# A change to a kernel

A Trainium2 kernel in raw Bass. Each change is traced through the code before it is run; then its result is given, and at the end why.

## The inputs

From the reference program:

~~~python
D_MODEL = 2048
BATCH = 1
SEQ = 256
DEPTH = 1
MIX_WIDTH = D_MODEL
DIFF_WIDTH = MIX_WIDTH // 2
MLA_WIDTH = MIX_WIDTH - DIFF_WIDTH
DIFF_HEAD_DIM = 64
DIFF_V_DIM = 2 * DIFF_HEAD_DIM
DIFF_HEADS = DIFF_WIDTH // DIFF_V_DIM
DIFF_ROT_DIM = DIFF_HEAD_DIM // 4
ROPE_THETA = 500000.0
LAMBDA_INIT_STD = 0.1
MLA_V_DIM = 128
MLA_HEADS = MLA_WIDTH // MLA_V_DIM
MLA_NOPE_DIM = 128
MLA_ROPE_DIM = 64
MLA_ROPE_THETA = 10000.0
Q_LORA_RANK = D_MODEL // 4
KV_LORA_RANK = D_MODEL // 8
D_FF = 4 * D_MODEL
Q_BLOCK = 128
NORM_EPS = 1e-6
N_MOD = 6
DIFF_Q_COLS = DIFF_HEADS * 2 * DIFF_HEAD_DIM
DIFF_K_COLS = DIFF_HEADS * 2 * DIFF_HEAD_DIM
DIFF_V_COLS = DIFF_HEADS * DIFF_V_DIM
IN_COLS = DIFF_Q_COLS + DIFF_K_COLS + DIFF_V_COLS + Q_LORA_RANK + KV_LORA_RANK + MLA_ROPE_DIM
HEAD_DIM = 128
MOBA_HEADS = 8
MOBA_BLOCK = 256
MOBA_TOPK = 3
DSA_HEADS = 8
IDX_HEADS = 16
IDX_DIM = 64
DSA_TOPK_MAX = 256
D_FF_2 = 4 * D_MODEL
ROPE_THETA_2 = 10000.0
Q_CHUNK = 32
RMS_EPS = 1e-6
def setup_inputs(seed=0):
    out = dict(first_inputs(seed))
    for name, value in second_inputs(seed + 1).items():
        if name != "x":
            out[name + "_2"] = value
    return out
def setup_inputs(seed=0):
    import zlib
    import numpy as np
    out = dict(_drawn_inputs(seed))
    spreads = {}
    factors = {'g_norm_mix': 5.476,
     'lambda_q1': 3.966,
     'lambda_k1': 5.527,
     'lambda_q2': 8.0,
     'lambda_k2': 8.0,
     'g_diff_sub': 4.765,
     'g_q_a': 8.0,
     'g_kv_a': 6.742,
     'g_norm_ffn': 2.827,
     'g_pre_mix_2': 2.905,
     'g_post_mix_2': 16.339,
     'g_pre_ffn_2': 49.662,
     'g_post_ffn_2': 89.151}
    for name, (base, spread) in spreads.items():
        noise = np.random.default_rng([zlib.crc32(name.encode()), seed]).standard_normal(out[name].shape)
        drawn = base * np.exp(spread * noise) if base else spread * noise
        out[name] = __import__('jax').numpy.asarray(drawn.astype(out[name].dtype))
    for name, factor in factors.items():
        out[name] = (out[name] * factor).astype(out[name].dtype)
    return out
~~~

## The kernel

This version passes the check below. Parts that the changes do not touch are left out, as marked.

~~~python
from contextlib import ExitStack
import numpy as np
import concourse.bass as bass
from concourse import mybir
ALU = mybir.AluOpType
ACT = mybir.ActivationFunctionType
AX = mybir.AxisListType
F32 = mybir.dt.float32
F32R = mybir.dt.float32r
I32 = mybir.dt.int32
P = 128
D = 2048
S = 256
QT = S // P
KT = D // P
EPS = 1e-6
HEADS = 8
# ... lines 18 to 30 left out
CK = 2
NC = 512
CHUNK = CK * NC
FULL, HALF = KT // CK, KT // CK // 2
RAW, SPLIT = 4, 4
# ... lines 36 to 41 stand in the diff
              ("qb", 4, 4 * (Q_RANK // P // CK)), ("kvb", 4, 4), ("out1", 8, 4 * FULL), ("ff1", 8 * QUARTERS, 8 * FULL * QUARTERS),
# ... lines 43 to 45 left out
    first, chunk, group = {}, 0, 0
    for name, groups, chunks in phases:
        first[name] = (chunk, group)
        chunk, group = chunk + chunks, group + groups
# ... lines 50 to 52 left out
    def turn(dim, half, width=P):
        m = np.zeros((P, P), np.float32)
        for j in range(P):
            r = j % dim
            if r < half:
                m[j + half, j] = -1.0
            elif r < 2 * half:
                m[j - half, j] = 1.0
        return m
# ... lines 62 to 73 left out
    rows = lambda m: np.concatenate([m[t * P:(t + 1) * P] for t in range(QT)], 1)
# ... lines 75 to 80 left out
    at, n = {}, 0
    for name, m in parts:
        at[name] = (n, n + m.shape[1])
# ... lines 84 to 89 left out
VEC, _n = {}, 0
for _rows in VEC_ROWS:
    for _name, _k in _rows:
        VEC[_name] = _n
        _n += _k
VECS = _n
# ... lines 96 to 98 left out
def build(nc, A, out, at):
    first = plan()
# ... lines 101 to 104 left out
    w_ada = [flat("w_ada"), flat("w_ada_2")]
# ... lines 106 to 109 left out
    with ctx:
        def sb(name, shape, dt=F32):
            return ctx.enter_context(nc.sbuf_tensor(name, shape, dt))
        def sem(name):
            return ctx.enter_context(nc.semaphore(name))
        xT = sb("xT", [P, KT, S])
        acts = sb("acts", [P, KT, 2 * S], F32R)
        sb("weights_shift", [P, 16])
        raw = [sb(f"raw{i}", [P, CHUNK]) for i in range(RAW)]
        hi = [sb(f"hi{i}", [P, CHUNK], F32R) for i in range(SPLIT)]
        lo = [sb(f"lo{i}", [P, CHUNK], F32R) for i in range(SPLIT)]
        ada_ring = [sb(f"ada_ring{i}", [P, D // ADA]) for i in range(ADA)]
        cross = sb("cross", [P, 4, S])
        consts = sb("consts_sb", [P, at["inv_d"][1]])
        vecs = sb("vecs", [P, VECS])
        mods = sb("mods", [P, 2 * N_MOD * KT])
        silu = sb("silu", [P, 3 * KT])
        cols = sb("cols", [P, 8, KT])
# ... lines 128 to 130 left out
        tables = sb("tables", [P, 4, S])
        wi = sb("wi", [P, QT, IDX_HEADS])
        top8 = sb("top8", [P, QT, 8])
        work = sb("work", [P, 7, 4 * S])
        with nc.sbuf_tensor("proj", [P, 56, S], F32) as proj:
# ... lines 136 to 138 left out
        ps = ctx.enter_context(nc.psum_tensor("ps", [P, 8, 512], F32))
        def const(name):
            a, b = at[name]
            return consts[:, a:b]
        ident, ones = const("ident"), const("ones")
# ... lines 144 to 146 left out
        ada_acc = lambda a: work[:, 2 * a:2 * a + 2, :].rearrange("p a n -> p (a n)")
        rstd = work[:, 6, 0:S]
        rstd2 = work[:, 6, S:2 * S]
# ... lines 150 to 157 stand in the diff
        stat_rows = work[:, 6, S:2 * S]
        head_root, head_mean, head_tmp = (work[:, 6, k * HEADS * QT:(k + 1) * HEADS * QT] for k in range(3))
# ... lines 160 to 163 left out
        pos_f = cross[0:1, 1, :]
# ... lines 165 to 170 stand in the diff
        start_ring = [proj[:, 16 + 8 * k:24 + 8 * k, :].rearrange("p t n -> p (t n)") for k in range(START)]
        DQ, DK, DV, QL, KL, KPE, VM, QN, QR, KN = 0, 8, 16, 24, 28, 52, 24, 32, 40, 44
        MQ, MK, MV, SQ, SK, SV, QI = 0, 8, 16, 24, 32, 40, 48
        GATE = (48, 52, 8, 12, 16, 20, 32, 36)
        vtok = lambda tile: proj[:, tile:tile + 8, :].rearrange("p (t a) n -> p t (a n)", t=QT)
# ... lines 176 to 181 left out
        hi_ready, lo_ready, weights_used = sem("hi_ready"), sem("lo_ready"), sem("weights_used")
# ... lines 183 to 185 left out
        ada_used, acc_cleared, seg_reduced, mod_ready = (sem(n) for n in ("ada_used", "acc_cleared", "seg_reduced", "mod_ready"))
        wide_ready, rows_summed, rows_copied = sem("wide_ready"), sem("rows_summed"), sem("rows_copied")
        SUMMED = {seg: k + 1 for k, seg in enumerate((4, 5, 6, 7, 8, 9, 10, 11))}
# ... lines 189 to 192 left out
        SUM_ROWS = {seg: v if seg in (9, 10, 11) else v.rearrange("p a n -> p (a n)") for seg, v in SUM_ROWS.items()}
# ... lines 194 to 200 stand in the diff
            sem(n) for n in ("pos_ready", "pos_spread", "pos_copied", "pool_step", "angle_ready", "sin_ready"))
        x_turned, x_ready = sem("x_turned"), sem("x_ready")
        dve_link = sem("dve_link")
# ... lines 204 to 209 stand in the diff
        x_updated = sem("x_updated")
        shift_step, shift_roped = sem("shift_step"), sem("shift_roped")
        turned, rope_step, roped, scored, masked, row_max, neg_max, exp_done, inv_sum, second_scaled, probs_ready = (
            sem(n) for n in ("turned", "rope_step", "roped", "scored", "masked", "row_max", "neg_max", "exp_done",
                             "inv_sum", "second_scaled", "probs_ready"))
        p_turned, pT_ready, pv_done, o_stored = (sem(n) for n in ("p_turned", "pT_ready", "pv_done", "o_stored"))
        dn_sq, dn_sum, dn_diagonal, dn_spread, dn_normed, dn_hi = (
            sem(n) for n in ("dn_sq", "dn_sum", "dn_diagonal", "dn_spread", "dn_normed", "dn_hi"))
        o_hi, o_split = sem("o_hi"), sem("o_split")
        wi_turned, wi_copied, ix_scored, ix_relu, ix_summed = (
# ... lines 220 to 225 stand in the diff
        KINDS = {"diff": (0, 4), "mla": (4, 2), "moba": (6, 2), "dsa": (8, 2)}
# ... lines 227 to 254 left out
        for name, tiles in NORMS:
            adds0[name] = count
# ... lines 257 to 262 stand in the diff
        for name, tiles in NORMS:
# ... lines 264 to 272 left out
        def _(sp):
# ... lines 274 to 283 left out
            for k, name in enumerate(("lambda_q1", "lambda_k1", "lambda_q2", "lambda_k2")):
# ... lines 285 to 315 stand in the diff
                    sp.wait_ge(ada_used, ADA * (4 * KT - 1))
                elif m < 4:
                    sp.wait_ge(scored, 8)
                elif m < 6:
                    sp.wait_ge(pv_done, 4)
# ... lines 321 to 324 left out
            def slot(n, width=NC):
                return raw[n % RAW][:, 0:CK * width].rearrange("p (t n) -> p t n", n=width)
            def groups(n0, d, w, col, per, t0=0):
                for u in range(2):
                    for c in range(per):
                        n = n0 + u * per + c
                        chunk(n, d, (slot(n), w[:, bass.ds(t0 + CK * c, CK), bass.ds(col + u * NC, NC)]))
            def loop(phase, w, col, pairs, per=FULL):
                n0 = first[phase][0]
# ... lines 334 to 341 stand in the diff
                chunk(n, 0, (slot(n), w[:, CK * c:CK * c + CK, 6 * NC:7 * NC]))
            for c in range(FULL):
                n = first["kvlat"][0] + c
                rows = w[:, CK * c:CK * c + CK, 7 * NC:7 * NC + 320]
# ... lines 346 to 392 left out
        def _(pool):
# ... lines 394 to 405 left out
            def link(ins):
                step[0] += 1
                ins.then_inc(pool_step, 1)
                pool.wait_ge(pool_step, step[0])
# ... lines 410 to 433 left out
# ... lines 434 to 440 stand in the diff
                    nc.gpsimd.memset(y[:, :, :], 0.0).then_inc(y_cleared, 1)
# ... lines 442 to 448 stand in the diff
        def _(act):
            def split_chunk(n, d=0):
                if n >= END:
                    return
                act.wait_ge(raw_landed[n % RAW], landed(n) + d * (16 // RAW))
                if n >= SPLIT:
                    act.wait_ge(weights_used, n - SPLIT + 1 + d)
                nc.scalar.activation(hi[n % SPLIT][:, :], raw[n % RAW][:, :], ACT.Copy).then_inc(hi_ready, 1)
            def group(n, g, per=FULL, d=0, dg=0, kind="plain", up=0, dup=0, tile=None, batches={}, after={}):
# ... lines 458 to 513 left out
            def norm_split(name, tile0=0, shift=None, tmp=norm_tmp):
                for q, (a, b) in enumerate(pieces_of(name)):
                    act.wait_ge(normed, split0[name] + q + 1)
                    if shift is None:
                        nc.scalar.activation(acts[:, tile0 + a:tile0 + b, 0:S], tmp[:, a:b, :], ACT.Copy).then_inc(n_hi, 1)
                    else:
                        for t in range(a, b):
                            last = nc.scalar.activation(acts[:, tile0 + t, 0:S], norm_tmp[:, t, :], ACT.Identity,
                                                        bias=mods[:, shift * KT + t:shift * KT + t + 1])
                        last.then_inc(n_hi, 1)
# ... lines 524 to 528 left out
            for t in range(QT):
                for q in range(4):
                    act.wait_ge(x_turned, 4 * t + q + 1)
                    nc.scalar.activation(xT[:, 4 * q:4 * q + 4, t * P:(t + 1) * P],
                                         ps[:, 4 * t + q, :].rearrange("p (j n) -> p j n", n=P), ACT.Copy).then_inc(x_ready, 1)
# ... lines 534 to 555 stand in the diff
# ... lines 556 to 567 left out
            def diff_step(i, extra={}):
                def at_1():
                    if i > 0:
                        diff_store(i - 1)
                    diff_exp(i, 0)
                hooks = {1: at_1, 4: lambda: diff_exp(i, 1), 5: lambda: diff_pT_copy(i, 0), 7: lambda: diff_pT_copy(i, 1)}
                hooks.update(extra)
                return hooks
            def copy_sums(*segs):
                for seg in segs:
                    act.wait_ge(rows_summed, SUMMED[seg])
                    nc.scalar.activation(SUM_ROWS[seg], ps[:, SUM_BANK[seg], :], ACT.Copy).then_inc(rows_copied, 1)
            def query_latent():
# ... lines 581 to 588 stand in the diff
# ... lines 589 to 661 left out
# ... lines 662 to 668 stand in the diff
# ... lines 669 to 686 left out
            feed_forward("ff1", 0, "final", xT)
# ... lines 688 to 694 stand in the diff
# ... lines 695 to 726 left out
            for q in range(4):
                act.wait_ge(x_updated, 4 + q + 1)
# ... lines 729 to 735 stand in the diff
# ... lines 736 to 741 left out
        def _(dve):
            links = [0]
            V = nc.vector
            def link(ins):
                links[0] += 1
                ins.then_inc(dve_link, 1)
                dve.wait_ge(dve_link, links[0])
            def split_chunk(n, d=0):
                if n >= END:
                    return
                dve.wait_ge(hi_ready, n + 1 + d)
                V.tensor_tensor(lo[n % SPLIT][:, :], raw[n % RAW][:, :], hi[n % SPLIT][:, :].bitcast(F32), ALU.subtract)\
                    .then_inc(lo_ready, 1)
            def ada(u, n, place, d=0, dcol=None):
# ... lines 756 to 759 left out
                dve.wait_ge(ada_used, ADA * (n - 1) + u + 1 + d * ADA)
# ... lines 761 to 779 stand in the diff
                    split_chunk(n + c + SPLIT, d)
# ... lines 781 to 790 left out
            def plain(dst):
                def run(left):
                    V.tensor_copy(dst, left).then_inc(group_out, 1)
                return run
            def values(dst):
                def run(left):
                    V.tensor_copy(dst, left.rearrange("p (t j) n -> p t (j n)", t=QT)).then_inc(group_out, 1)
                return run
# ... lines 799 to 889 left out
            def scale_cols(k, g, seg):
                link(V.scalar_tensor_tensor(cols[:, k, :], mods[:, seg * KT:(seg + 1) * KT], 1.0, vecs[:, VEC[g]:VEC[g] + KT],
                                            ALU.add, ALU.mult))
                return lambda t: cols[:, k, t:t + 1]
# ... lines 894 to 896 left out
            def rope(x, cos, sin, bank=4):
                k, n = ropes[0], x.shape[1]
                ropes[0] += 1
                rot = ps[:, bank:bank + (n + 1) // 2, :].rearrange("p b (j n) -> p (b j) n", n=S)[:, 0:n, :]
                dve.wait_ge(turned, k + 1)
                V.tensor_tensor(cross[:, 0:n, :], rot, spread(sin, n), ALU.mult).then_inc(rope_step, 1)
                V.tensor_tensor(x, x, spread(cos, n), ALU.mult).then_inc(rope_step, 1)
                dve.wait_ge(rope_step, 2 * k + 2)
                V.tensor_tensor(x, x, cross[:, 0:n, :], ALU.add).then_inc(roped, 1)
                dve.wait_ge(roped, k + 1)
# ... lines 907 to 941 left out
# ... lines 942 to 957 stand in the diff
# ... lines 958 to 974 left out
            def diff_step(i, extra={}):
                def at_3():
                    if 3 in extra:
                        extra[3]()
                    diff_max(i, 1)
                hooks = {c: f for c, f in extra.items() if c != 3}
                hooks.update({0: lambda: diff_max(i, 0), 2: lambda: diff_probs(i, 0), 3: at_3, 5: lambda: diff_probs(i, 1)})
                return hooks
            def rope_keys(h):
                return lambda: rope(proj[:, DK + 4 + 2 * h:DK + 6 + 2 * h, :], cos_d, sin_d, 7)
# ... lines 985 to 992 stand in the diff
            group(*first["kvlat"], tiles=3, out=kv_latent, after=diff_step(3, {
# ... lines 994 to 1115 left out
                mla_max(1, 0)
# ... lines 1117 to 1123 stand in the diff
            for p, (g, q, c) in enumerate(OUT1):
# ... lines 1125 to 1129 left out
                if p == out1_last[g]:
                    dve.wait_ge(weights_used, n0 + p + 1)
                    residual(range(4 * q, 4 * q + 4), 2)(out_banks(g0 + g))
# ... lines 1133 to 1139 stand in the diff
                with dve.Fori(0, 2) as i:
# ... lines 1141 to 1161 left out
            def middle_segments():
# ... lines 1163 to 1169 stand in the diff
                V.memset(pair_wide[:, :, 0:16], 1.0)
# ... lines 1171 to 1292 left out
            squared_groups("o2", "post", 0, lambda q: [(10 * KT + 8 + (0, 3, 5)[q] + k, 4, 0) for k in range((3, 2, 2)[q])] if q < 3 else (),
                           lambda q: plain(y[:, 4 * q:4 * q + 4, :]), output_after)
# ... lines 1295 to 1301 stand in the diff
            spread_root(tok(0))
            dve.wait_ge(rs_spread, spreads[0])
            norm_split("preffn", xT, scale, lambda t: mod(9, t), ps[:, 5, S:2 * S])
            dve.wait_ge(acts_ready, split_done["preffn"])
# ... lines 1306 to 1311 left out
# ... lines 1312 to 1318 stand in the diff
# ... lines 1319 to 1326 left out
        def _(pe):
# ... lines 1328 to 1331 left out
            def product(h, l, right, out, start, stop):
                M(out, h, right[:, 0:S], start=start, stop=False)
                M(out, h, right[:, S:2 * S], start=False, stop=False)
                return M(out, l, right[:, 0:S], start=False, stop=stop)
            def group(n, g, per=FULL, d=0, dg=0, src=acts, tile0=0, width=NC, places=(0, 1, 2, 3), fresh=None, middle=None, batches={},
# ... lines 1337 to 1339 left out
                for c in range(per):
# ... lines 1341 to 1352 left out
                    last.then_inc(weights_used, 1)
                    if middle is not None and c == MIDDLE:
                        middle()
                    if c in batches:
# ... lines 1357 to 1364 stand in the diff
                for t in range(QT):
# ... lines 1366 to 1370 left out
            def value_group(n, g, middle=None, batches={}, pairs=False, after={}):
                free(g)
                for c in range(FULL):
# ... lines 1374 to 1380 left out
                    last.then_inc(weights_used, 1)
                    if middle is not None and c == MIDDLE:
                        middle()
                    if c in batches:
# ... lines 1385 to 1392 stand in the diff
                    for u in range(2):
                        group(n0 + u * per, g0 + u, per, i * (2 * per), i * 2, tile0=tile0, fresh=fresh if u == 0 else None)
            turns = [0]
            def turn(matrix, x, g, bank=4):
                k, n = turns[0], x.shape[1]
                turns[0] += 1
                if k > 0:
                    pe.wait_ge(roped, k)
                pe.wait_ge(group_out, g + 1)
                for b in range(0, n, 2):
# ... lines 1403 to 1423 stand in the diff
                    last.then_inc(seg_reduced, 1)
            def spread_sum(name, bank=4):
                tiles = norm_tiles[name]
                if tiles > 4:
                    pe.wait_ge(sq_added, adds0[name] + tiles // 4 - 1)
                else:
                    pe.wait_ge(sq_ready, piece0[name] + 1)
                tiles = min(tiles, 4)
                for j in range(tiles):
                    last = M(ps[:, bank, 0:S], ones, sq_sum[:, j, :], start=j == 0, stop=j == tiles - 1)
                last.then_inc(sum_spread, 1)
# ... lines 1435 to 1449 left out
            for t in range(QT):
                for q in range(4):
                    for j in range(4):
                        last = nc.tensor.transpose(ps[:, 4 * t + q, j * P:(j + 1) * P], xtok()[:, t, (4 * q + j) * P:(4 * q + j + 1) * P], ident)
# ... lines 1454 to 1490 stand in the diff
# ... lines 1491 to 1531 left out
# ... lines 1532 to 1552 stand in the diff
                    pe.wait_ge(dn_sq, h + 1)
                    for c in range(HEADS * QT // 2):
                        at = h * HEADS * QT // 2 + c
                        last = M(ps[:, 4, at:at + 1], work[:, h, c * P:(c + 1) * P], ones[:, 0:1], start=True, stop=True)
                last.then_inc(dn_sum, 1)
            def rows_3():
# ... lines 1559 to 1565 stand in the diff
# ... lines 1566 to 1571 left out
                group(n0 + 2 * u, g0 + u, 2, tile0=8, width=384, places=(0, 1, 2), fresh={0: (acts_ready, split0["qlat"] + 1)} if u == 0 else None,
                      after={c: hooks[2 * u + c] for c in range(2) if 2 * u + c in hooks})
# ... lines 1574 to 1669 left out
            def step_scores(i, t):
                if i == 0:
# ... lines 1672 to 1682 stand in the diff
# ... lines 1683 to 1823 left out
    table, at = constants()
# ... lines 1825 to 1833 left out
~~~

## The check

Each version is built for the chip and then run in the instruction-level simulator with its race detector on. The run must end, and the outputs must be finite and agree with the reference within bounds. A version can fail by a data race, a semaphore race, a deadlock, NaN or inf, wrong values, a read of memory that it has not written, or a refusal by the build. The simulator fills memory that was never written with NaN and refuses most reads of bytes that still belong to an earlier tile.

## Change 1, to the kernel above

~~~diff
--- before.py
+++ after.py
@@ -36,6 +36,9 @@
 MIDDLE = 4
 START = 4
 ADA = 2
+OPEN = 3
+BLOCKS = 4
+PAIRS, EARLY = 3, 2
 N_MOD = 6
 def plan():
     phases = [("qk1", 4, 4 * FULL), ("v1", 2, 2 * FULL), ("qlat", 1, FULL), ("kvlat", 1, FULL),
@@ -150,8 +153,10 @@
         root_tmp = work[:, 6, 2 * S:3 * S]
         silu_wide = work[:, 2, 0:32 * KT].rearrange("p (k n) -> p k n", n=32)
         mod_rows = work[:, 2, NC:2 * NC]
+        block_rows = [work[:, 3, 0:NC], mod_rows]
         diff_pT = work[:, 5, :].rearrange("p (k j n) -> p k j n", k=QT, j=2)
-        pair_tiles = [[ada_ring[0][:, :], ada_ring[1][:, :]], [work[:, 0, :], work[:, 1, :]]]
+        pair_tiles = [[ada_ring[0][:, :], ada_ring[1][:, :]], [work[:, 0, :], work[:, 1, :]],
+                      [proj[:, 36 + 4 * u:40 + 4 * u, :].rearrange("p t n -> p (t n)") for u in range(2)]]
         tok = lambda k: work[:, 6, QT * k:QT * k + QT]
         diagonal = work[:, 6, 2 * S:3 * S].rearrange("p (t n) -> p t n", t=QT)
         pair_wide = work[:, 2, 0:32 * KT].rearrange("p (k n) -> p k n", n=32)
@@ -165,6 +170,7 @@
         pos = work[:, 4, 0:S]
         ang = [work[:, 4, (1 + k) * S:(2 + k) * S] for k in range(3)]
         norm_tmp, kv_norm_tmp = proj[:, 32:48, :], proj[:, 30:32, :]
+        block_tmp = [proj[:, 48 + 4 * i:52 + 4 * i, :] for i in range(2)]
         sq_sum, sq_piece = proj[:, 48:52, :], [proj[:, 52:56, :], cross]
         stat_piece = [sq_sum, cross[:, :, :], sq_piece[0], sq_sum]
         stat_cols = ps[:, 4, S:S + 2 * QT]
@@ -194,7 +200,7 @@
         scale_tiles = ([ada_ring[u][:, :] for u in range(2)]
                       + [proj[:, 8 + 4 * k:12 + 4 * k, :].rearrange("p t n -> p (t n)") for k in range(4)])
         scale_landed = [sem(f"scale_landed{i}") for i in range(6)]
-        pair_landed = [sem(f"pair_landed{i}") for i in range(2)]
+        pair_landed = [sem(f"pair_landed{i}") for i in range(PAIRS)]
         vecs_turned, vecs_ready, silu_exp = (sem(n) for n in ("vecs_turned", "vecs_ready", "silu_exp"))
         lam_exp_in, lam_exp, lam_row, lam_spread, lam_ready = (sem(n) for n in ("lam_exp_in", "lam_exp", "lam_row", "lam_spread", "lam_ready"))
         pos_ready, pos_spread, pos_copied, pool_step, angle_ready, sin_ready = (
@@ -204,6 +210,7 @@
         sq_ready, sq_added, sum_spread, normed, n_hi, acts_ready = (
             sem(n) for n in ("sq_ready", "sq_added", "sum_spread", "normed", "n_hi", "acts_ready"))
         mean_ready, root_taken = sem("mean_ready"), sem("root_taken")
+        rows_block, turned_block, mods_block = sem("rows_block"), sem("turned_block"), sem("mods_block")
         y_cleared = sem("y_cleared")
         stat_copied = sem("stat_copied")
         stat_ready, stat_read, rs_diagonal, rs_spread = (sem(n) for n in ("stat_ready", "stat_read", "rs_diagonal", "rs_spread"))
@@ -220,6 +227,10 @@
             sem(n) for n in ("wi_turned", "wi_copied", "ix_scored", "ix_relu", "ix_summed"))
         y_turned, y_copied = sem("y_turned"), sem("y_copied")
         PARTS = {first[p][0] + c: k for p, k in (("kvlat", 2), ("qb", 4), ("ki2", 2)) for c in range(FULL)}
+        FIRST = OPEN * FULL
+        PER_BLOCK = FIRST // BLOCKS
+        block_chunks = [(c, g) for c in range(FULL // BLOCKS) for g in range(OPEN)]
+        pair_after = {FIRST + 5 * p // 4: p for p in range(2 * KT)}
         def landed(n):
             return 16 * sum(PARTS.get(m, 1) for m in range(n % RAW, n + 1, RAW))
         PLACE = (0, 2, 1, 3)
@@ -257,6 +268,8 @@
             count += {"mix": 3}.get(name, 0)
         def pieces_of(name):
             tiles = norm_tiles[name]
+            if name == "mix":
+                return [(t, t + 2) for t in range(0, KT, 2)]
             return [(0, 2), (2, 4), (4, 8), (8, 12), (12, 16)] if tiles == KT else [(0, tiles)]
         norm_tiles = dict(NORMS)
         split0, count = {}, 0
@@ -285,31 +298,27 @@
                 load(lam_rows[0:1, k * DIFF_DH:(k + 1) * DIFF_DH], A[name])
             load(pos_i, A["positions"])
             sp.dma_start(xtok(), A["x"][0].rearrange("(t p) d -> p t d", p=P)).then_inc(x_landed, 16)
-            def start_tile(u, n, seg, row):
-                if n is not None:
-                    sp.wait_ge(ada_used, n)
-                sp.dma_start(start_ring[u], w_ada[0][row, seg * D:(seg + 1) * D]).then_inc(start_landed[u], 16)
-            for u in range(START):
-                start_tile(u, None, 0, slice(u * P, (u + 1) * P))
-            for s in range(2):
-                with sp.Fori(0, KT // START - (s == 0)) as i:
-                    for u in range(START):
-                        k = START * (s == 0) + u
-                        start_tile(u, i * (START * ADA) + ADA * (KT * s + k - START + 1), s, bass.ds(i * (START * P) + k * P, P))
+            def start_tile(n):
+                b, s, m = n // 8, 1 - n % 8 // 4, n % 4
+                if n >= START:
+                    sp.wait_ge(ada_used, ADA * (n - START + 1))
+                rows = w_ada[0][4 * P * m:4 * P * (m + 1), s * D + b * NC:s * D + (b + 1) * NC]
+                sp.dma_start(start_ring[n % START].rearrange("p (t n) -> p t n", n=NC), rows.rearrange("(t p) n -> p t n", p=P))\
+                    .then_inc(start_landed[n % START], 16)
             def chunk(n, d, *parts):
                 if n >= RAW:
                     sp.wait_ge(lo_ready, n - RAW + 1 + d)
                 for dst, src in parts:
                     sp.dma_start(dst, src).then_inc(raw_landed[n % RAW], 16)
-                if n % 2 and 0 <= (n - 3) // 2 < 2 * KT:
-                    ada_pair((n - 3) // 2)
+                if n - 1 in pair_after and pair_after[n - 1] >= EARLY:
+                    ada_pair(pair_after[n - 1])
             def ada_pair(p):
-                if p >= 2:
-                    sp.wait_ge(ada_used, ADA * (2 * KT + p - 1))
+                if p >= PAIRS - 1:
+                    sp.wait_ge(ada_used, ADA * (2 * KT + p - PAIRS + 1))
                 seg, k, half = 2 + p // KT, p % KT, D // ADA
                 for u in range(2):
-                    sp.dma_start(pair_tiles[p % 2][u], w_ada[0][k * P:(k + 1) * P, seg * D + u * half:seg * D + (u + 1) * half])\
-                        .then_inc(pair_landed[p % 2], 16)
+                    sp.dma_start(pair_tiles[p % PAIRS][u], w_ada[0][k * P:(k + 1) * P, seg * D + u * half:seg * D + (u + 1) * half])\
+                        .then_inc(pair_landed[p % PAIRS], 16)
             def scale_half(m):
                 k, u, half = m // 2, m % 2, D // ADA
                 if m < 2:
@@ -334,8 +343,19 @@
                 with sp.Fori(0, pairs) as i:
                     groups(n0, i * (2 * per), w, i * (2 * NC) + col, per)
             w = tiled["w_in"]
-            for pair in range(2):
-                groups(2 * FULL * pair, 0, w, 2 * pair * NC, FULL)
+            for b in range(BLOCKS):
+                for n in range(8 * b + (2 if b else 0), 8 * b + 8):
+                    start_tile(n)
+                for j, (c, g) in enumerate(block_chunks):
+                    n, k = PER_BLOCK * b + j, 4 * b + CK * c
+                    if j >= RAW and b + 1 < BLOCKS:
+                        start_tile(8 * (b + 1) + j - RAW)
+                    chunk(n, 0, (slot(n), w[:, k:k + CK, g * NC:(g + 1) * NC]))
+            for p in range(EARLY):
+                ada_pair(p)
+            for c in range(FULL):
+                n = FIRST + c
+                chunk(n, 0, (slot(n), w[:, CK * c:CK * c + CK, OPEN * NC:(OPEN + 1) * NC]))
             groups(first["v1"][0], 0, w, 4 * NC, FULL)
             for c in range(FULL):
                 n = first["qlat"][0] + c
@@ -434,7 +454,7 @@
             nc.gpsimd.memset(ang[2], 0.0).then_inc(angle_ready, 1)
             for s in range(5, 2 * N_MOD):
                 if s == 5:
-                    pool.wait_ge(seg_reduced, 5)
+                    pool.wait_ge(seg_reduced, 3)
                     for a in range(3):
                         nc.gpsimd.memset(ada_acc(a), 0.0).then_inc(acc_cleared, 1)
                     pool.wait_ge(ada_used, ADA * KT * 5)
@@ -442,7 +462,7 @@
                 if s == 11:
                     pool.wait_ge(x_updated, 8)
                     nc.gpsimd.memset(y[:, :, :], 0.0).then_inc(y_cleared, 1)
-                    pool.wait_ge(seg_reduced, 11)
+                    pool.wait_ge(seg_reduced, 9)
                     nc.gpsimd.memset(ada_acc(0), 0.0).then_inc(acc_cleared, 1)
                 segment(KT * s, w_ada[s // N_MOD], s % N_MOD)
         @block.scalar
@@ -534,22 +554,37 @@
             act.wait_ge(x_ready, 4 * QT)
             for q in range(4):
                 square("mix", q, xT)
-            act.wait_ge(angle_ready, 1)
-            nc.scalar.activation(tables[:, :, :], tables[:, :, :], ACT.Sin).then_inc(sin_ready, 1)
             norm_root()
             def copy_rows(seg):
                 act.wait_ge(ada_used, ADA * KT * (seg + 1))
-                if seg:
-                    act.wait_ge(seg_reduced, seg)
-                nc.scalar.activation(mod_rows, ps[:, min(5 + seg, 6), :], ACT.Copy).then_inc(rows_copied, 1)
-            copy_rows(0)
-            for n in range(SPLIT):
-                split_chunk(n)
-            copy_rows(1)
-            act.wait_ge(mod_ready, 2)
-            norm_split("mix", shift=0)
-            for g in range(4):
-                group(FULL * g, g)
+                act.wait_ge(turned_block, 2 * BLOCKS) if seg == 2 else act.wait_ge(seg_reduced, seg - 2)
+                nc.scalar.activation(mod_rows, ps[:, 6, :], ACT.Copy).then_inc(rows_copied, 1)
+            def copy_block(i):
+                act.wait_ge(ada_used, ADA * START * (i + 1))
+                if i >= 2:
+                    act.wait_ge(turned_block, i - 1)
+                nc.scalar.activation(block_rows[i % 2], ps[:, 6 + i % 2, :], ACT.Copy).then_inc(rows_block, 1)
+            def block_hi(b, c):
+                act.wait_ge(normed, split0["mix"] + 2 * b + c + 1)
+                for t in range(CK * c, CK * c + CK):
+                    k = 4 * b + t
+                    last = nc.scalar.activation(acts[:, k, 0:S], block_tmp[b % 2][:, t, :], ACT.Identity, bias=mods[:, k:k + 1])
+                last.then_inc(n_hi, 1)
+            for b in range(BLOCKS):
+                copy_block(2 * b)
+                copy_block(2 * b + 1)
+                for j in range(2):
+                    split_chunk(PER_BLOCK * b + j)
+                act.wait_ge(mods_block, 2 * b + 2)
+                for c in range(FULL // BLOCKS):
+                    block_hi(b, c)
+                for j in range(2, PER_BLOCK):
+                    split_chunk(PER_BLOCK * b + j)
+            for j in range(SPLIT):
+                split_chunk(FIRST + j)
+            act.wait_ge(angle_ready, 1)
+            nc.scalar.activation(tables[:, :, :], tables[:, :, :], ACT.Sin).then_inc(sin_ready, 1)
+            group(FIRST, OPEN)
             def diff_exp(i, t):
                 act.wait_ge(neg_max, 2 * i + t + 1)
                 s = ps[:, 4:6, :].rearrange("p b (j n) -> p (b j) n", n=S)
@@ -581,8 +616,8 @@
                 act.wait_ge(group_out, first["kvlat"][1])
                 square("qlat", 0, proj[:, QL:QL + 4, :])
             n0, g0 = first["v1"]
-            group(n0, g0, after=diff_step(0, {0: lambda: copy_rows(2)}))
-            group(n0 + FULL, g0 + 1, after=diff_step(1))
+            group(n0, g0, after=diff_step(0))
+            group(n0 + FULL, g0 + 1, after=diff_step(1, {3: lambda: copy_rows(2)}))
             group(*first["qlat"], after=diff_step(2))
             group(*first["kvlat"], after=diff_step(3, {0: query_latent, 3: norm_root, 6: lambda: norm_split("qlat", 8)}))
             def key_latent():
@@ -662,7 +697,7 @@
             output_square(3)
             copy_stats("ffn")
             root(tok(0), tok(1))
-            act.wait_ge(mod_ready, 5)
+            act.wait_ge(mod_ready, 3)
             norm_split("ffn", shift=3)
             def feed_forward(phase, up0, name, src):
                 n0, g0 = first[phase]
@@ -688,7 +723,7 @@
             copy_stats("final")
             root(tok(0), tok(1))
             root(tok(3), tok(1))
-            act.wait_ge(mod_ready, 8)
+            act.wait_ge(mod_ready, 6)
             norm_split("premix", shift=6)
             n0, g0 = first["qk2a"]
             for g in range(4):
@@ -729,7 +764,7 @@
                 piece_square("preffn", q, xT)
             copy_stats("preffn")
             root(tok(0), tok(1))
-            act.wait_ge(mod_ready, 11)
+            act.wait_ge(mod_ready, 9)
             norm_split("preffn", shift=9)
             feed_forward("ff2", 4 * QUARTERS, "postffn", y)
             copy_stats("postffn")
@@ -761,19 +796,15 @@
                 V.scalar_tensor_tensor(part, ada_ring[u][:, :].unsqueeze(1), col, part, ALU.mult, ALU.add).then_inc(ada_used, 1)
             def clear(k, acc, reduced=0):
                 if reduced:
-                    dve.wait_ge(seg_reduced, reduced)
+                    dve.wait_ge(seg_reduced, reduced - 2)
                 V.memset(ada_acc(acc), 0.0).then_inc(acc_cleared, 1)
                 dve.wait_ge(acc_cleared, k - 4)
             def finish_row(seg):
-                dve.wait_ge(seg_reduced, seg + 1)
+                dve.wait_ge(seg_reduced, seg - 1)
                 b = VEC["b_ada"] + seg * KT
                 V.tensor_tensor(mods[:, seg * KT:(seg + 1) * KT].rearrange("p (j c) -> p j c", c=4),
                                 ps[:, TURN_BANK.get(seg, 7), :].rearrange("p (c j n) -> p n j c", c=4, j=4)[:, 0],
                                 vecs[:, b:b + KT].rearrange("p (j c) -> p j c", c=4), ALU.add).then_inc(mod_ready, 1)
-            def finish(seg):
-                dve.wait_ge(seg_reduced, seg + 1)
-                b = VEC["b_ada"] + seg * KT
-                V.tensor_tensor(mods[:, seg * KT:(seg + 1) * KT], ps[:, 5 + seg % 3, 0:KT], vecs[:, b:b + KT], ALU.add).then_inc(mod_ready, 1)
             def group(n, g, per=FULL, d=0, dg=0, tiles=4, adas=(), out=None, middle=None, batches={}, after={}):
                 halves = ADA * len(adas)
                 for c in range(per):
@@ -942,16 +973,48 @@
             for q in range(4):
                 add_squares("mix", q)
             root("mix")
-            finish_row(0)
-            for n in range(SPLIT):
-                split_chunk(n)
-            finish_row(1)
-            dve.wait_ge(mod_ready, 2)
-            norm_split("mix", xT, scale_cols(0, "g_norm_mix", 1), lambda t: mod(0, t), rstd)
+            def finish_block(i):
+                b, s = i // 2, 1 - i % 2
+                at = s * KT + 4 * b
+                dve.wait_ge(turned_block, i + 1)
+                ins = V.tensor_tensor(mods[:, at:at + 4], ps[:, 6 + i % 2, 0:4], vecs[:, VEC["b_ada"] + at:VEC["b_ada"] + at + 4], ALU.add)
+                ins.then_inc(mods_block, 1)
+                dve.wait_ge(mods_block, i + 1)
+            def block_normed(b, c):
+                for t in range(CK * c, CK * c + CK):
+                    k = 4 * b + t
+                    last = V.scalar_tensor_tensor(block_tmp[b % 2][:, t, :], xT[:, k, :], cols[:, 0, k:k + 1], rstd, ALU.mult, ALU.mult)
+                last.then_inc(normed, 1)
+            def block_low(b, c):
+                dve.wait_ge(n_hi, split0["mix"] + 2 * b + c + 1)
+                for t in range(CK * c, CK * c + CK):
+                    k = 4 * b + t
+                    last = V.scalar_tensor_tensor(acts[:, k, S:2 * S], block_tmp[b % 2][:, t, :], mod(0, k),
+                                                  acts[:, k, 0:S].bitcast(F32), ALU.add, ALU.subtract)
+                last.then_inc(acts_ready, 1)
+            for b in range(BLOCKS):
+                n0 = PER_BLOCK * b
+                finish_block(2 * b)
+                at = slice(4 * b, 4 * b + 4)
+                link(V.scalar_tensor_tensor(cols[:, 0, at], mods[:, KT + 4 * b:KT + 4 * b + 4], 1.0,
+                                            vecs[:, VEC["g_norm_mix"] + 4 * b:VEC["g_norm_mix"] + 4 * b + 4], ALU.add, ALU.mult))
+                for c in range(FULL // BLOCKS):
+                    block_normed(b, c)
+                finish_block(2 * b + 1)
+                split_chunk(n0)
+                block_low(b, 0)
+                split_chunk(n0 + 1)
+                block_low(b, 1)
+                for j in range(2, PER_BLOCK):
+                    split_chunk(n0 + j)
+            split_chunk(FIRST)
+            for g in range(OPEN):
+                split_chunk(FIRST + g + 1)
+                dve.wait_ge(weights_used, FIRST - OPEN + g + 1)
+                plain(proj[:, DQ + 4 * g:DQ + 4 * g + 4, :])(ps[:, 2 * g:2 * g + 2, :].rearrange("p b (j n) -> p (b j) n", n=S))
             dve.wait_ge(sin_ready, 1)
-            for g in range(4):
-                group(FULL * g, g, out=plain(proj[:, DQ + 4 * g:DQ + 4 * g + 4, :]),
-                      middle=g and (lambda: rope(proj[:, DQ + 4 * g - 4:DQ + 4 * g, :], cos_d, sin_d)) or None)
+            group(FIRST, OPEN, out=plain(proj[:, DQ + 4 * OPEN:DQ + 4 * OPEN + 4, :]),
+                  after={2 * g + 2: lambda g=g: rope(proj[:, DQ + 4 * g:DQ + 4 * g + 4, :], cos_d, sin_d) for g in range(OPEN)})
             def diff_max(i, t):
                 dve.wait_ge(scored, 2 * i + t + 1)
                 s = ps[:, 4:6, :].rearrange("p b (j n) -> p (b j) n", n=S)
@@ -985,8 +1048,8 @@
             dve.wait_ge(lam_ready, 1)
             n0, g0 = first["v1"]
             group(n0, g0, out=values(vtok(DV)[:, :, 0:NC]), after=diff_step(0, {1: rope_keys(0), 3: rope_keys(1)}))
-            group(n0 + FULL, g0 + 1, out=values(vtok(DV)[:, :, NC:2 * NC]), after=diff_step(1, {3: lambda: finish_row(2)}))
-            group(*first["qlat"], out=plain(proj[:, QL:QL + 4, :]), after=diff_step(2))
+            group(n0 + FULL, g0 + 1, out=values(vtok(DV)[:, :, NC:2 * NC]), after=diff_step(1))
+            group(*first["qlat"], out=plain(proj[:, QL:QL + 4, :]), after=diff_step(2, {3: lambda: finish_row(2)}))
             def kv_latent(left):
                 V.tensor_copy(proj[:, KL:KL + 2, :], left[:, 0:2, :])
                 V.tensor_copy(proj[:, KPE, :], left[:, 2, :]).then_inc(group_out, 1)
@@ -1117,7 +1180,7 @@
             hooks = {2: lambda: mla_probs(0, 0), 3: lambda: mla_probs(0, 1), 7: first_low, 9: lambda: mla_probs(1, 0),
                      10: lambda: mla_max(1, 1), 11: lambda: mla_probs(1, 1), 14: lambda: mla_low(1)}
             def third_sum():
-                dve.wait_ge(mod_ready, 5)
+                dve.wait_ge(mod_ready, 3)
                 ffn_scale.append(scale_cols(1, "g_norm_ffn", 4))
             ffn_scale = []
             hooks.update({29: lambda: finish_row(4), 30: third_sum})
@@ -1133,7 +1196,7 @@
             dve.wait_ge(stat_ready, stat_at["ffn"] + 1)
             inverse_root(stat_cols[:, 0:QT], 1.0 / D, tok(0), tok(1), tok(2))
             spread_root(tok(0))
-            dve.wait_ge(mod_ready, 5)
+            dve.wait_ge(mod_ready, 3)
             dve.wait_ge(rs_spread, 1)
             norm_split("ffn", xT, ffn_scale[0], lambda t: mod(3, t), ps[:, 5, 0:S])
             def up_groups(n, g, k, dn=0, dg=0, dk=0, adas=lambda i, u: ()):
@@ -1163,7 +1226,7 @@
                 for seg in (5, 6, 7):
                     finish_row(seg)
                 clear(8, 0, 6)
-                dve.wait_ge(mod_ready, 8)
+                dve.wait_ge(mod_ready, 6)
                 premix.append(scale_cols(2, "g_pre_mix_2", 7))
                 link(V.tensor_tensor(cols[:, 2, :], cols[:, 2, :], vecs[:, VEC["g_final"]:VEC["g_final"] + KT], ALU.mult))
                 g_final = vecs[:, VEC["g_final"]:VEC["g_final"] + KT].unsqueeze(2).to_broadcast([P, KT, 16])
@@ -1295,7 +1358,7 @@
             scale_piece("post", g0 + 3, 3, 3)
             post("post", 5)
             finish_row(10)
-            dve.wait_ge(mod_ready, 11)
+            dve.wait_ge(mod_ready, 9)
             scale = scale_cols(4, "g_pre_ffn_2", 10)
             dve.wait_ge(stat_ready, stat_at["preffn"] + 1)
             inverse_root(stat_cols[:, 0:QT], 1.0 / D, tok(0), tok(1), tok(2))
@@ -1312,7 +1375,7 @@
             up_groups(n0 + 8 * FULL * e, g0 + 8 * e, 4 * QUARTERS + 4 * e, adas=lambda i, u: [(11 * KT + 12 + u, 0, i * 2, i * 2)])
             def last_segment():
                 finish_row(11)
-                dve.wait_ge(mod_ready, 12)
+                dve.wait_ge(mod_ready, 10)
                 post_cols("g_post_ffn_2", 11, 5)
             def down_after(q):
                 hooks = {4: lambda: scale_piece("postffn", g0 + 8 * e + 4 + q - 1, q - 1, 5)} if q else {}
@@ -1357,8 +1420,8 @@
                         index_batch(batches[c])
                     if c in after:
                         after[c]()
-                    if pairs and c % 2:
-                        pair((n + c) // 2)
+                    if pairs and n + c in pair_after:
+                        pair(pair_after[n + c])
             def normed_pieces(name):
                 return {a: (acts_ready, split0[name] + q + 1) for q, (a, b) in enumerate(pieces_of(name))}
             def value_product(out, k, hw, lw, start, stop):
@@ -1385,8 +1448,8 @@
                         index_batch(batches[c])
                     if c in after:
                         after[c]()
-                    if pairs and c % 2:
-                        pair((n + c) // 2)
+                    if pairs and n + c in pair_after:
+                        pair(pair_after[n + c])
             def loop(phase, pairs, per=FULL, tile0=0, fresh=None):
                 n0, g0 = first[phase]
                 with pe.Fori(0, pairs) as i:
@@ -1403,21 +1466,14 @@
                     m = min(2, n - b)
                     last = M(ps[:, bank + b // 2, 0:m * S], const(matrix), x[:, b:b + m, :], start=True, stop=True)
                 last.then_inc(turned, 1)
-            def reduce_segment(seg, acc):
-                pe.wait_ge(ada_used, ADA * KT * (seg + 1))
-                if seg >= 3:
-                    pe.wait_ge(mod_ready, seg - 2)
-                for t in range(KT):
-                    last = M(ps[:, 5 + seg % 3, t:t + 1], ada_acc(acc)[:, t * P:(t + 1) * P], ones[:, 0:1], start=True, stop=True)
-                last.then_inc(seg_reduced, 1)
             def sum_rows(seg, acc):
                 pe.wait_ge(ada_used, ADA * KT * (seg + 1))
                 for j in range(4):
                     last = M(ps[32 * j:32 * j + 32, SUM_BANK[seg], :], ones[:, 0:32], ada_acc(acc)[:, j * NC:(j + 1) * NC], start=True, stop=True)
                 last.then_inc(rows_summed, 1)
             def turn_sums(*segs):
-                pe.wait_ge(rows_copied, 4 + SUMMED[segs[-1]])
-                pe.wait_ge(mod_ready, segs[0])
+                pe.wait_ge(rows_copied, 2 + SUMMED[segs[-1]])
+                pe.wait_ge(mod_ready, segs[0] - 2)
                 for seg in segs:
                     for c in range(4):
                         last = nc.tensor.transpose(ps[:, TURN_BANK[seg], c * P:(c + 1) * P], SUM_ROWS[seg][:, c * P:(c + 1) * P], ident)
@@ -1454,37 +1510,70 @@
                     last.then_inc(x_turned, 1)
             pe.wait_ge(x_ready, 4 * QT)
             pe.wait_ge(wide_ready, 1)
-            for s in range(2):
-                for k in range(KT):
-                    n = KT * s + k
-                    pe.wait_ge(start_landed[n % START], 16 * (n // START + 1))
+            def start_tile(n):
+                i, m = n // START, n % START
+                pe.wait_ge(start_landed[m], 16 * (i + 1))
+                if m == 0 and i >= 2:
+                    pe.wait_ge(mods_block, i - 1)
+                for j in range(4):
+                    last = M(ps[32 * j:32 * j + 32, 6 + i % 2, :], silu_wide[:, 4 * m + j, :], start_ring[m][:, j * NC:(j + 1) * NC],
+                             start=m == 0, stop=m == START - 1)
+                last.then_inc(ada_used, ADA)
+            def turn_block(i):
+                pe.wait_ge(rows_block, i + 1)
+                for c in range(4):
+                    last = M(ps[:, 6 + i % 2, c:c + 1], block_rows[i % 2][:, c * P:(c + 1) * P], const("pick")[:, 0:1],
+                             start=c == 0, stop=c == 3)
+                last.then_inc(turned_block, 1)
+            def start_chunk(n):
+                b, (c, g) = n // PER_BLOCK, block_chunks[n % PER_BLOCK]
+                if g == 0:
+                    pe.wait_ge(acts_ready, split0["mix"] + 2 * b + c + 1)
+                pe.wait_ge(lo_ready, n + 1)
+                h = hi[n % SPLIT][:, :].rearrange("p (t n) -> p t n", n=NC)
+                l = lo[n % SPLIT][:, :].rearrange("p (t n) -> p t n", n=NC)
+                for t in range(CK):
+                    k = 4 * b + CK * c + t
                     for j in range(4):
-                        last = M(ps[32 * j:32 * j + 32, 5 + s, :], silu_wide[:, k, :], start_ring[n % START][:, j * NC:(j + 1) * NC],
-                                 start=k == 0, stop=k == KT - 1)
-                    last.then_inc(ada_used, ADA)
-                if s == 0:
-                    spread_sum("mix")
+                        js = slice(j * P, (j + 1) * P)
+                        last = product(h[:, t, js], l[:, t, js], acts[:, k, :], ps[:, 2 * g + j // 2, (j % 2) * S:(j % 2 + 1) * S],
+                                       k == 0 and j % 2 == 0, k == KT - 1 and j % 2 == 1)
+                last.then_inc(weights_used, 1)
+            for m in range(START):
+                start_tile(m)
+            spread_sum("mix")
+            turn_block(0)
+            for m in range(START):
+                start_tile(START + m)
+            turn_block(1)
+            for b in range(BLOCKS):
+                for j in range(PER_BLOCK):
+                    start_chunk(PER_BLOCK * b + j)
+                    if j >= 2 and b + 1 < BLOCKS:
+                        start_tile(8 * (b + 1) + j - 2)
+                if b + 1 < BLOCKS:
+                    start_tile(8 * (b + 1) + 4)
+                    turn_block(2 * b + 2)
+                    for m in range(5, 8):
+                        start_tile(8 * (b + 1) + m)
+                    turn_block(2 * b + 3)
             def turn_rows(seg):
-                pe.wait_ge(rows_copied, seg + 1)
-                if seg:
-                    pe.wait_ge(mod_ready, seg)
+                pe.wait_ge(rows_copied, seg - 1)
+                pe.wait_ge(mods_block, 2 * BLOCKS) if seg == 2 else pe.wait_ge(mod_ready, seg - 2)
                 for c in range(4):
                     last = nc.tensor.transpose(ps[:, 7, c * P:(c + 1) * P], mod_rows[:, c * P:(c + 1) * P], ident)
                 last.then_inc(seg_reduced, 1)
             def pair(p):
                 seg, k = 2 + p // KT, p % KT
-                pe.wait_ge(pair_landed[p % 2], 32 * (p // 2 + 1))
+                pe.wait_ge(pair_landed[p % PAIRS], 32 * (p // PAIRS + 1))
                 if k == 0:
-                    pe.wait_ge(rows_copied, seg)
+                    pe.wait_ge(mods_block, 2 * BLOCKS) if seg == 2 else pe.wait_ge(rows_copied, seg - 2)
                 for j in range(4):
                     last = M(ps[32 * j:32 * j + 32, 6, :], silu_wide[:, k, :],
-                             pair_tiles[p % 2][j // 2][:, (j % 2) * NC:(j % 2 + 1) * NC], start=k == 0, stop=k == KT - 1)
+                             pair_tiles[p % PAIRS][j // 2][:, (j % 2) * NC:(j % 2 + 1) * NC], start=k == 0, stop=k == KT - 1)
                 last.then_inc(ada_used, ADA)
-            turn_rows(0)
-            turn_rows(1)
-            for g in range(4):
-                group(FULL * g, g, pairs=True, fresh=normed_pieces("mix") if g == 0 else None,
-                      middle=g and (lambda: turn("turn_diff", proj[:, DQ + 4 * g - 4:DQ + 4 * g, :], g - 1)) or None)
+            group(FIRST, OPEN, pairs=True,
+                  after={2 * g + 1: lambda g=g: turn("turn_diff", proj[:, DQ + 4 * g:DQ + 4 * g + 4, :], OPEN - 1) for g in range(OPEN)})
             def diff_scores(i, t):
                 if t == 0:
                     pe.wait_ge(roped, 3 if i < 2 else 5)
@@ -1532,21 +1621,21 @@
             def turn_keys(h):
                 return lambda: turn("turn_diff", proj[:, DK + 4 + 2 * h:DK + 6 + 2 * h, :], first["v1"][1] - 1, 7)
             def rows_2():
-                pe.wait_ge(o_stored, 1)
+                pe.wait_ge(o_stored, 2)
                 turn_rows(2)
             def query_sum():
                 pe.wait_ge(o_stored, 3)
                 spread_sum("qlat", 7)
             n0, g0 = first["v1"]
             value_group(n0, g0, pairs=True, after=diff_step(0, {1: turn_keys(0), 3: turn_keys(1)}, (roped, 5)))
-            value_group(n0 + FULL, g0 + 1, pairs=True, after=diff_step(1, {2: rows_2}, (mod_ready, 3)))
-            group(*first["qlat"], pairs=True, after=diff_step(2))
+            value_group(n0 + FULL, g0 + 1, pairs=True, after=diff_step(1))
+            group(*first["qlat"], pairs=True, after=diff_step(2, {2: rows_2}, (mod_ready, 1)))
             group(*first["kvlat"], width=384, places=(0, 1, 2), pairs=True, after=diff_step(3, {2: query_sum}, (mean_ready, 2)))
             def key_sum():
                 pe.wait_ge(probs_ready, 8)
                 spread_sum("kvlat", 5)
             def key_turn():
-                pe.wait_ge(rows_copied, 4)
+                pe.wait_ge(rows_copied, 2)
                 turn("turn64", proj[:, KPE:KPE + 1, :], first["qb"][1] - 1, 6)
             def head_sums():
                 for h in range(2):
@@ -1559,7 +1648,7 @@
                 pe.wait_ge(o_stored, 4)
                 turn_rows(3)
             def head_spread():
-                pe.wait_ge(mod_ready, 4)
+                pe.wait_ge(mod_ready, 2)
                 pe.wait_ge(roped, 6)
                 for h in range(2):
                     pe.wait_ge(dn_diagonal, h + 1)
@@ -1672,11 +1761,11 @@
                     pe.wait_ge(shift_roped, 8 + 2 + 1)
                     pe.wait_ge(ix_relu, BATCHES)
                     if t:
-                        pe.wait_ge(rows_copied, 4 + SUMMED[9])
+                        pe.wait_ge(rows_copied, 2 + SUMMED[9])
                 elif t:
                     pe.wait_ge(o_stored, 4 + i)
                 elif i == 1:
-                    pe.wait_ge(mod_ready, 10)
+                    pe.wait_ge(mod_ready, 8)
                 b = step_banks(i, t)
                 for j in range(4):
                     last = M(b[:, j % 2, (j // 2) * S:(j // 2 + 1) * S], proj[:, QUERY[i] + j, t * P:(t + 1) * P], proj[:, KEYS[i] + j, :],
~~~

### Trace

1. Hunks in order.
 - Constants `OPEN=3, BLOCKS=4, PAIRS=3, EARLY=2`. With FULL=8: `FIRST`=24, `PER_BLOCK`=6, `block_chunks`=[(0,0),(0,1),(0,2),(1,0),(1,1),(1,2)].
 - New views: `block_rows` (work[3,0:512] and `mod_rows`), a third pair slot at proj 36:44, and `block_tmp` at proj 48:52 and 52:56. New semaphores `rows_block`, `turned_block`, `mods_block`. `pieces_of("mix")` gives eight pieces of two tiles.
 - SP: `start_tile` fetches 4 row tiles × 512 columns; `ada_pair` goes to three slots; q/k chunks are reordered by block.
 - Pool, ACT, DVE, PE: `seg_reduced`, `mod_ready` and `rows_copied` thresholds drop by two. Groups 0 to 2 run blockwise in banks 0 to 5; group 3 stays ordinary. The `Sin` moves later. Segment 2's rows are copied and turned one step later.

2. Start tiles, values. Tile n has b=n//8, s=1 for n%8<4, m=n%4, rows 512m to 512m+511. PE writes `ps[32*j:32*j+32, 6+i%2, :]` with `silu_wide[:, 4*m+j, :]`, so quadrant j sums row tiles 4m+j over m. Each quadrant gets its own start at m=0. `turn_block` then contracts partitions with `const("pick")[:, 0:1]`. The result is right if that column is one at 0, 32, 64 and 96 only. Its definition is in the lines left out; no printed line contradicts it. Output column c is feature b*512+c*128+m, that is tile 4b+c, and `finish_block` writes `mods[:, s*KT+4*b ...]` with the same bias offset. The indices agree.

3. Flags in `turn_block`: `start=c==0` clears the whole bank over four quadrants; columns 1 to 3 find clear bits and overwrite. The Trainium skill's PSUM page states exactly this. Each column is written once, so nothing is lost.

4. Can bank 6 or 7 be overwritten early? `start_tile` with m=0, i>=2 waits `mods_block >= i-1`, which means finish_block(i-2) has read that bank; the ACT copy preceded turn_block(i-2). For i=2 the wait is 1, i=3 is 2, i=7 is 6. For i=0,1 the banks last held x transposes, covered by `x_ready, 4*QT`. Earlier users come before transposes that already fill all eight banks. Pair 0 enters bank 6 after `mods_block, 2*BLOCKS`. No two engines meet in a bank here.

5. `block_rows` reuse: copy_block(2) needs turned_block 1, copy_block(3) needs 2, copy_block(7) needs 6. copy_rows(2) into `mod_rows` needs 8. Every earlier reader is finished by then.

6. Start ring: SP waits `ADA*(n-3)`. Tile 4 waits 2 (tile 0 done), tile 12 waits 18 (tile 8 done), tile 31 waits 56 (tile 27 done). `start_landed[m]` is awaited at 16*(i+1), with one DMA in flight per semaphore. Proj 16:48 does not touch `block_tmp`.

7. Deadlock over the first blocks? SP: tiles 0 to 7, chunks 0 to 3, tile 8 (wait 10), chunk 4 (lo_ready 1), tile 9, chunk 5 (lo_ready 2), tiles 10 to 15, chunk 6. Tile 12 waits for PE tile 8, which follows start_chunk(2); tile 15 waits for tile 11, after chunk 5; all these chunks are already issued. ACT's copy_block(2) wants ada_used 24, which tile 11 gives. PE then does tile 12, turn_block(2) with rows_block 3, tiles 13 to 15; ACT's copy_block(3) wants 32 and gets it. Then chunk 6. Middle and last blocks repeat this, and block 3 issues no further tiles.

8. ACT and DVE inside a block: ACT splits two chunks, waits `mods_block 2b+2`, then `block_hi`. DVE finishes 2b, normalises both pieces, finishes 2b+1, lows chunk n0, then `block_low(b,0)` on n_hi. DVE's second finish needs turn_block(2b+1), which needs ACT's second copy, done before the splits. For b=1, ACT's split(6) waits weights_used 3 and split(7) waits 4; PE has passed chunk 5. It flows.

9. `block_tmp[0]` overlays `sq_sum`. PE reads it in spread_sum; DVE writes it after `root("mix")`, which needs that sum. Block 2 rewrites it after DVE's wait on block 0's n_hi, so ACT has read it. DVE reading its own normalised tiles passes through normed, ACT, n_hi, which is a real completion chain. That matters, since the DRAIN alone is no fence.

10. `start_chunk`: k=4b+2c+t runs 0 to 15 for each g. Start on j even clears one bank; j odd overwrites clear bits. SP's weights are tiles k:k+2 and columns g*512, matching. Bank 4 held the mix sum; chunk 2 writes it after acts_ready, which needs rstd. acts_ready counts 2b+c+1, one per piece. The computation of split0 is partly hidden, but `normed`, `n_hi` and `acts_ready` share it.

11. Evacuation: DVE waits weights_used 22, 23, 24, the last chunks (21, 22, 23) of g=0, 1, 2. The layout `(b j)` matches j//2, j%2. Does group 3 overwrite an uncopied bank? Its `free` and banks are hidden; scores and turns use 4 and up, so ordinary groups alternate in 0 to 3, and group 3 would follow g=1. The three turns into banks 4 and 5 wait group_out 3, after g=2 was copied.

12. Chunks 24 to 27 are lowed before DVE's group lows 28 onward. Turns at PE c=1,3,5 and ropes at DVE c=2,4,6: turn 1 after chunk 27 waits roped 1; DVE at c=2 needs chunk 30's hi, which ACT gives after weights_used 27, already reached. Turn 2 likewise needs weights_used 29. `sin_ready` precedes the ropes.

13. Pairs: keys 24+5p//4 are distinct, p=31 at 62. Pairs 0 and 1 go before chunk 24, pair 2 after chunk 27's DMA. Pair 2 waits ada_used 64, so proj 36:44 has left the start ring. Pair 3 waits 66, pair 0 consumed. Landing is 32*(p//3+1). p=31 is issued at chunk 63, inside kvlat. The scale load into `ada_ring` waits for 31 pairs; slot 0's last user is p=30, since 30%3=0. qlat's norm_tmp is proj 32:36, clear of 36; QN and QR are written first in qb, after pair 31. The place of the diff outputs is hidden.

14. Segment 2: pair 15 follows chunk 42, giving ada_used 96; ACT hook 3 of chunk 40's group copies; pair 16 after chunk 44 waits rows_copied 1. ACT has by then split to 47, so PE can reach 42. turn_rows(2) at qlat c=2 waits o_stored 2, given by ACT at c=1 of that step; DVE finish_row(2) waits seg_reduced 1; PE waits mod_ready 1. copy_rows(3) waits seg_reduced 1. No ring forms.

15. Renumbering: mod_ready 5, 8, 11, 12 become 3, 6, 9, 10; seg_reduced 5, 11 become 3, 9; `rows_copied` 4+SUMMED becomes 2+SUMMED. All printed waits drop by the two removed increments.

16. Forecast: no printed line leads to a fault. The riskiest new access is the third pair slot over the start ring, closed by `sp.wait_ge(ada_used, ADA * (2 * KT + p - PAIRS + 1))`. What remains is the hidden `pick` column and hidden bank choice. A pass is expected.

Verdict before the run: it passes the check (chance of passing: 83 in 100).

### Result

The version passed the check. It also gave the right result on a Trainium2 chip.

## Why change 1 passed

A near version deadlocked:

~~~text
DeadlockException: Deadlock detected!
simulate(): machine quiescent with 13 timeline(s) still parked — deadlock:
  Core 0: PE waits for DVE, DVE waits for ACT, ACT waits for SP, SP waits for PE.
  The program has branches, so an instruction said to be still to come may never run.
  Core 0: PE is stuck at I-9385 (EventSemaphore, just before kernel.py:1465): roped (Sem178) is 1 and must be >= 2. DVE I-5061 (TensorTensor, kernel.py:934) would add 1, but comes 3 instructions after I-5056, where DVE is stuck; 5 more instructions would add to it.
[cut]
~~~

From that version to this one:

~~~diff
--- before.py
+++ after.py
@@ -39,5 +39,5 @@
 OPEN = 3
 BLOCKS = 4
-PAIRS = 3
+PAIRS, EARLY = 3, 2
 N_MOD = 6
 def plan():
@@ -307,10 +307,10 @@
                     .then_inc(start_landed[n % START], 16)
             def chunk(n, d, *parts):
-                if n in pair_after:
-                    ada_pair(pair_after[n])
                 if n >= RAW:
                     sp.wait_ge(lo_ready, n - RAW + 1 + d)
                 for dst, src in parts:
                     sp.dma_start(dst, src).then_inc(raw_landed[n % RAW], 16)
+                if n - 1 in pair_after and pair_after[n - 1] >= EARLY:
+                    ada_pair(pair_after[n - 1])
             def ada_pair(p):
                 if p >= PAIRS - 1:
@@ -352,4 +352,6 @@
                         start_tile(8 * (b + 1) + j - RAW)
                     chunk(n, 0, (slot(n), w[:, k:k + CK, g * NC:(g + 1) * NC]))
+            for p in range(EARLY):
+                ada_pair(p)
             for c in range(FULL):
                 n = FIRST + c
~~~

The easiest place to break is the order of weight chunks and modulation pairs on SP during group 3. PE's turn 2, after chunk 29, waits `roped` 2. That count comes from the DVE hook at c=4, and DVE at c=4 also splits chunk 32 (24+4+4), so it needs ACT's hi of 32, which needs SP's chunk 32.

The near version ran `ada_pair(pair_after[n])` before the chunk. Pair 7 has key 24+35//4 = 32, and its wait is ADA*(32+7-3+1) = 74, that is pair 4 consumed. PE consumes pair 4 (key 29) only after turn 2, because `after[c]()` precedes `pair(pair_after[n + c])`. That closes PE, DVE, ACT, SP. The message names this ring and PE's `roped` at 1, needing 2. That SP stands at pair 7 is recounted from the code, since its instruction is cut.

Here `if n - 1 in pair_after and pair_after[n - 1] >= EARLY:` stands after the chunk's DMAs, so pair 7 follows chunk 33. Chunk 32 is already issued, rope 1 runs, turn 2 passes, and pair 4 is consumed. The deciding rule comes from the code: a blocked wait on SP's queue holds back every DMA issued behind it.

The trace in hindsight. The forecast was right, but the decisive ring was never traced. Step 12 followed turns and ropes through `weights_used` only, leaving out SP's pair waits. Step 13 counted slots, keys and waits ("Pair 2 after chunk 27's DMA", correct) without asking what PE must pass before it frees a slot. Joining them at pair 7, chunk 32 and turn 2 was needed.

Steps 2, 10, 11 and 13 rested partly on left-out lines: the `pick` column, `split0`, group 3's banks, and where the diff outputs lie. The simulator pass settles these for this version, and the reported chip run agrees on the result. Steps 7 and 14 traced comparable rings properly.

To carry over. When prefetches with a slot-reuse wait share one DMA queue with the main stream, take each prefetch and check that the consumer freeing its slot needs no main-stream chunk queued behind it, hooks on the other engines included.
